# Transformer layer combining attention, a state-space branch and gated projections

A Trainium2 kernel in Tile, and a series of changes to it. Each change is traced through the code, then its result is given.

The kernel runs input projections, a state-space scan, eight-head attention, three stages (`s`) of eight Strassen-like units (`u`) with seven products each, and a final gate. TensorE multiplies operands split into high and low parts, VectorE, ScalarE and GpSimd split and combine tiles, and nearly all loads and stores go through the sync queue. Python generators registered with `bg` advance one step per `tick`, which fixes the code order of their instructions. Tiles of one tag share a fixed number of slots, and a slot is handed on only after every access to the tile that holds it. Thirty-one fillers multiply `w_proj` blocks by the `pT` table in `self.fx`, which sits in the `zz` and `t4` slots: four at `b >= NB`, 24 from `F_AT` and three in the first gate block.

## The inputs

The reference program's inputs, by name, type and shape:

~~~text
x: float32 [1, 1024, 2048]
p: float32 [1, 1, 1024, 256]
norm_mix: float32 [1, 2048]
w_in: float32 [1, 2048, 4608]
q_norm: float32 [1, 128]
k_norm: float32 [1, 128]
ssm_a_re: float32 [1, 2, 64, 64]
ssm_a_im: float32 [1, 2, 64, 64]
ssm_log_dt: float32 [1, 2, 64]
ssm_b_re: float32 [1, 2, 64, 64, 16]
ssm_b_im: float32 [1, 2, 64, 64, 16]
ssm_c_re: float32 [1, 2, 64, 16, 64]
ssm_c_im: float32 [1, 2, 64, 16, 64]
ssm_d: float32 [1, 1024]
w_glu: float32 [1, 1024, 2048]
b_glu: float32 [1, 2048]
w_out: float32 [1, 2048, 2048]
norm_ple: float32 [1, 2048]
w_ple_gate: float32 [1, 2048, 2048]
w_ple_proj: float32 [1, 256, 2048]
norm_final: float32 [2048]
~~~

## The kernel

This version passes the check below. Parts that the changes do not touch are left out, as marked.

~~~python
import math
from contextlib import ExitStack
import concourse.bass as bass
import concourse.tile as tile
from concourse import mybir
from concourse.masks import make_identity
from concourse._compat import with_exitstack
F32 = mybir.dt.float32
F32R = mybir.dt.float32r
I32 = mybir.dt.int32
ALU = mybir.AluOpType
AF = mybir.ActivationFunctionType
AX = mybir.AxisListType
SEQ = 1024
DM = 2048
KD = 16
HD = 128
NH = 8
NKV = 2
REP = NH // NKV
NG = 64
T = 8
C = 128
EPS = 1e-6
MAGIC = 12582912.0
# ... lines 26 to 30 left out
NPA, NPB = 60, 48
P_G, P_AR, P_AI, P_RHO, P_C = 0, 24, 40, 56, 57
P_E, P_W = 0, 24
class Lazy:
    def __init__(self, make):
        self.make, self.t = make, None
    def get(self):
        if self.t is None:
            self.t = self.make()
        return self.t
    def __getitem__(self, idx):
        return Lazy(lambda: self.get()[idx])
def ssm_params(nc, pool, are, aim, ldt, sgn, prm_a, prm_b):
    ops = []
    def g(a):
        return a.get() if isinstance(a, Lazy) else a
    def new(dt=F32):
        return Lazy(lambda: pool.tile([128, NG], dt, name="sp", tag="sp", bufs=28))
    def pair():
        return Lazy(lambda: pool.tile([128, 2, NG], F32, name="sq", tag="sq", bufs=10))
    def tt(a, b, op, out=None, eng=nc.vector):
        out = new() if out is None else out
        ops.append(lambda: eng.tensor_tensor(g(out), g(a), g(b), op))
        return out
    def mul(a, b, out=None):
        return tt(a, b, ALU.mult, out)
    def ts(a, s1, op0, s2=None, op1=None, out=None):
        out = new() if out is None else out
        if s2 is None:
            ops.append(lambda: nc.vector.tensor_scalar(g(out), g(a), s1, None, op0))
        else:
            ops.append(lambda: nc.vector.tensor_scalar(g(out), g(a), s1, s2, op0, op1))
        return out
    def stt(a, s, b, op0, op1, out=None):
        out = new() if out is None else out
        ops.append(lambda: nc.vector.scalar_tensor_tensor(g(out), g(a), s, g(b), op0, op1))
        return out
    def rnd(a):
        return ts(ts(a, MAGIC, ALU.add), -MAGIC, ALU.add)
    def horner(x, coefs):
        acc = ts(x, coefs[-1], ALU.mult)
        for c in coefs[-2::-1]:
            acc = stt(acc, c, x, ALU.add, ALU.mult)
        return acc
    def pow2(n):
        t = ts(n, 127.0, ALU.add, 8388608.0, ALU.mult)
        i = new(I32)
        ops.append(lambda: nc.vector.tensor_copy(g(i), g(t)))
        return Lazy(lambda: g(i).bitcast(F32))
    def exp_parts(x):
        n = rnd(ts(x, 1.0 / math.log(2.0), ALU.mult))
        r = stt(n, -LN2_HI, x, ALU.mult, ALU.add)
        r = stt(n, -LN2_LO, r, ALU.mult, ALU.add)
        p = horner(r, [1.0 / math.factorial(k) for k in range(1, 9)])
        n1 = ts(n, -126.0, ALU.max, 127.0, ALU.min)
        n2 = ts(tt(n, n1, ALU.subtract), -126.0, ALU.max, 127.0, ALU.min)
        return p, pow2(n1), pow2(n2)
    def both(a):
        return Lazy(lambda: g(a)[:, None, :].to_broadcast((128, 2, NG)))
    def cmul(a, b, eng=nc.vector):
        t1 = tt(a, both(b[:, 0]), ALU.mult, pair(), eng)
        t2 = tt(a, both(b[:, 1]), ALU.mult, pair(), eng)
        out = pair()
        tt(t1[:, 0], t2[:, 1], ALU.subtract, out[:, 0], eng)
        tt(t1[:, 1], t2[:, 0], ALU.add, out[:, 1], eng)
        return out
    def cols(part, j, step):
        return Lazy(lambda: prm_b.get()[part, :, j : j + step + 1 : step].rearrange("p g r -> p r g"))
    def copy(out, a, eng=nc.vector):
        ops.append(lambda: eng.tensor_copy(g(out), g(a)))
    def power(re, im, k, rot):
        pl = nc.gpsimd
        n = 1 << k
        if k == 0:
            ops.append(lambda: pl.memset(prm_a[:, :, re], 1.0))
            ops.append(lambda: pl.memset(prm_a[:, :, im], 0.0))
            for c, r in ((re, 0), (im, 1)):
                copy(prm_a[:, :, c + 1], rot[:, r], pl)
# ... lines 109 to 114 left out
        for o, x, op in ((0, 0, ALU.subtract), (1, 1, ALU.add)):
            tt(src[0], by[x], ALU.mult, t[0], pl)
            tt(src[1], by[1 - x], ALU.mult, t[1], pl)
            tt(t[0], t[1], op, dst[o], pl)
    x = ts(ldt, -250.0, ALU.max, 150.0, ALU.min)
    p, f1, f2 = exp_parts(x)
    dt = mul(stt(p, 1.0, f1, ALU.add, ALU.mult), f2)
    lre = ts(are, -1e-4, ALU.min)
    xa = ts(mul(lre, dt), -250.0, ALU.max)
    p, f1, f2 = exp_parts(xa)
# ... lines 125 to 153 left out
    for j in range(7):
# ... lines 155 to 158 left out
        if j < 6:
            rot = cmul(rot, rot, pl)
    ops.append(lambda: pl.tensor_scalar(prm_a[:, :, P_G : P_G + 8], prm_a[:, :, P_G + 16 : P_G + 24], -1.0, None, ALU.mult))
    lam = pair()
    l1 = tt(mul(em1, cs), cm1, ALU.add)
# ... lines 164 to 166 left out
    rden = new()
    ops.append(lambda: nc.vector.reciprocal(g(rden), g(den)))
    mul(tt(mul(l1, lre), mul(li, aim), ALU.add), rden, prm_a[:, :, P_C + 1])
    mul(tt(mul(li, lre), mul(l1, aim), ALU.subtract), rden, prm_a[:, :, P_C + 2])
# ... lines 171 to 173 left out
    mul(rho4, rho4, prm_a[:, :, P_RHO])
    ops.append("table a")
    e0 = pair()
    ops.append(lambda: nc.vector.memset(g(e0[:, 0]), 1.0))
    ops.append(lambda: nc.vector.memset(g(e0[:, 1]), 0.0))
    e = e0
    fw, bw = slice(0, 64), slice(64, 128)
    for n in range(T + 1):
        if n < T:
            for part, t in ((fw, T - 1 - n), (bw, n)):
                copy(cols(part, P_W + t, 8), e[part])
        if n > 0:
            c = cmul(e, conj)
            for part, t in ((fw, T - n), (bw, n - 1)):
                copy(cols(part, P_E + 8 + t, 8), c[part])
        if n < T:
            e = cmul(e, lam) if n else lam
    for a, b in ((P_E + 16, P_E), (P_W, P_W + 16), (P_W + 8, P_W + 8)):
        ops.append(lambda a=a, b=b: nc.vector.tensor_scalar(
            prm_b.get()[:, :, b : b + 8], prm_b.get()[:, :, a : a + 8], -1.0, None, ALU.mult))
    ops.append("table b")
    return ops
class Kernel:
    NBIG = 33
    BUFS = {
        "W": 2, "tab": 1, "E": 1, "WT": 1, "r1": 1, "r2": 1, "vr": 1, "z": 1,
        "tz": 2, "tq": 2, "zz": 1, "t4": 1,
    }
    XRAW = ("tz", "tq", "zz", "t4")
    CYCLE = ("W", "W", "tab", "E", "WT", "r1", "r2", "vr", "z")
    W_DMA, W_SPLIT = 4, 2
    SSM_PERIOD = 13
    F_AT = (
        {(0, 0, i) for i in (1, 2, 4, 5)}
        | {(s, 7, i) for s in range(3) for i in (3, 4, 5, 6)}
        | {(s, 0, i) for s in range(1, 3) for i in (0, 1, 2, 4)}
    )
    def __init__(self, ctx, tc, ins, out):
        self.tc, self.nc, self.ctx = tc, tc.nc, ctx
        self.i, self.out = ins, out
        def pool(name, **kw):
            return ctx.enter_context(tc.tile_pool(name=name, **kw))
        self.const = pool("const", bufs=1)
        self.big = pool("big", bufs=self.NBIG)
        self.wp = pool("wp", bufs=4)
        self.sm = pool("sm", bufs=1)
        self.ps = pool("ps", bufs=1, space=bass.MemoryType.PSUM)
        self.dr = pool("dr", bufs=1, space=bass.MemoryType.DRAM)
        self.ncyc = 0
        self.bgs, self.fq, self.nt, self.paced = [], [], 0, False
    def bg(self, gen):
        self.bgs.append(gen)
    def tick(self):
        self.nt += 1
        for g in list(self.bgs):
            try:
                next(g)
            except StopIteration:
                self.bgs.remove(g)
        if self.fq and self.fq[0][0] <= self.nt and (not self.paced or self.nt % 5 != 4):
            self.fill(*self.fq.pop(0)[1:])
    def drain(self):
        while self.bgs or self.fq:
            self.tick()
    def b4(self, name, shape=(128, SEQ), dt=F32):
        return self.big.tile(list(shape), dt, name=name, tag="big")
    def t2k(self, tag, shape=(128, 512), dt=F32):
        pool = self.sm if tag in self.XRAW else self.sp
        return pool.tile(list(shape), dt, name=tag, tag=tag, bufs=self.BUFS[tag])
    def cyc(self, tags=CYCLE):
        self.ncyc += 1
        return self.t2k(tags[(self.ncyc - 1) % len(tags)])
    def psA(self, name):
        return self.ps.tile([128, SEQ], F32, name=name, tag="A", bufs=2)
    def psC(self, name, shape=(128, 512)):
        return self.ps.tile(list(shape), F32, name=name, tag="C", bufs=4)
    @staticmethod
    def half(h):
        return slice(512 * h, 512 * h + 512)
    def split(self, H, L, src, scale=None):
        nc = self.nc
        if scale is None:
            nc.scalar.copy(H, src)
            nc.vector.tensor_tensor(L, src, H.bitcast(F32), ALU.subtract)
        else:
            nc.scalar.activation(H, src, AF.Copy, scale=scale)
            nc.vector.scalar_tensor_tensor(L, src, scale, H.bitcast(F32), ALU.mult, ALU.subtract)
    def split_pool(self, H, L, src):
        nc = self.nc
        nc.gpsimd.tensor_copy(H, src)
        nc.gpsimd.tensor_tensor(L, src, H.bitcast(F32), ALU.subtract)
# ... lines 265 to 280 left out
    def colsum(self, sqs):
        pc = self.psC("cs")
        for i, sq in enumerate(sqs):
            for b in range(4):
                c, s = 4 * i + b, slice(128 * b, 128 * b + 128)
                self.nc.tensor.matmul(pc[:, c : c + 1], sq[:, s], self.ones[:, 0:1], start=True, stop=True)
        return pc[:, 0 : 4 * len(sqs)]
    def spread(self, cols):
        dg = self.t2k("tq", (128, 4, 128))
        for b in range(4):
            self.nc.vector.tensor_scalar(dg[:, b], self.ident, cols[:, b : b + 1], None, ALU.mult)
        return dg.rearrange("p b c -> p (b c)")
    def rows(self, dg):
        pc = self.psC("bc")
        self.nc.tensor.matmul(pc, self.ones, dg, start=True, stop=True)
        return pc
    def w_plan(self):
        q = []
        def tile_(w, nk):
            q.extend((w[:, 128 * j : 128 * min(j + 4, nk)], min(4, nk - j)) for j in range(0, nk, 4))
        w_in = self.i["w_in"]
        first = self.order[:2]
        for j in range(4):
            for kind, n in first:
                q.append((w_in[self.COL[kind] + n, :, self.half(j)], 4))
        for kind, n in self.order[2:]:
            tile_(w_in[self.COL[kind] + n], KD)
        self.w_end = len(q)
        for hf in range(2):
            for n in range(16):
                tile_(self.i["w_gate"][n], 16)
                if (hf, n) == (1, 15):
                    tile_(self.i["w_proj"][n], 2)
        self.wq = q
        self.w_raw, self.w_hl = [], []
        self.wi = 0
    def w_dma(self):
        src, k = self.wq[len(self.w_raw)]
        raw = self.wp.tile([128, 512], F32, name="wraw", tag="wraw", bufs=3)
        self.nc.sync.dma_start(raw[:, : k * 128], src)
        self.w_raw.append(raw)
    def w_split(self):
        n = len(self.w_hl)
        k = self.wq[n][1]
        H = self.wp.tile([128, 4, 128], F32R, name="wH", tag="wH", bufs=4)
        L = self.wp.tile([128, 4, 128], F32R, name="wL", tag="wL", bufs=4)
        self.split(H[:, :k], L[:, :k], self.w_raw[n].rearrange("p (k m) -> p k m", m=128)[:, :k])
        self.w_raw[n] = None
        self.w_hl.append((H, L))
    def w_next(self):
        n = self.wi
        while len(self.w_raw) < min(n + self.W_DMA + 1, self.w_end):
            while len(self.w_hl) < len(self.w_raw) - 2:
                self.w_split()
            self.w_dma()
        while len(self.w_hl) < min(n + self.W_SPLIT + 1, self.w_end):
            self.w_split()
        self.wi += 1
# ... lines 339 to 341 left out
    def sw_plan(self):
# ... lines 343 to 347 left out
        ):
            for pr in pairs:
                self.su.append([w[n][:, 128 * k : 128 * k + 512] for n in pr for k in (k0, k0 + 4)])
        self.sr, self.shl, self.sg = {}, {}, 0
    def sw_dma(self, u, blocks):
        if u < len(self.su):
            for j in blocks:
                r = self.bk.tile([128, 512], F32, name="sraw", tag="sraw", bufs=5)
                self.nc.sync.dma_start(r, self.su[u][j])
                self.sr[u, j] = r
    def sw_sum(self, u, o, a, b, op):
        if o not in self.sr and isinstance(o[1], str):
            self.sr[o] = self.wp.tile([128, 512], F32, name="wraw", tag="wraw", bufs=3)
        eng = self.nc.vector if 18 <= u < 23 else self.nc.gpsimd
        eng.tensor_tensor(self.sr[o], self.sr[a], self.sr[b], op)
    def sw_prep(self, g):
# ... lines 364 to 368 left out
        H = self.wp.tile([128, 4, 128], F32R, name="wH", tag="wH", bufs=4)
        L = self.wp.tile([128, 4, 128], F32R, name="wL", tag="wL", bufs=4)
# ... lines 371 to 395 left out
    def sw_next(self):
        g = self.sg
        self.sg += 1
        for j in range(g, g + 4):
            if j not in self.shl:
                self.sw_prep(j)
        return self.shl.pop(g)
    def consts(self):
        nc, c = self.nc, self.const
        self.vec = c.tile([128, 80], F32, name="vec")
# ... lines 406 to 412 left out
        self.ident = c.tile([128, 128], F32, name="ident")
        make_identity(nc, self.ident)
        self.ones = c.tile([128, 128], F32, name="ones")
        nc.gpsimd.memset(self.ones, 1.0)
        self.dT = c.tile([64, NG], F32, name="dT")
        self.rope_t = c.tile([128, 2, 64], F32, name="rope_t")
        self.rq = c.tile([128, NH * T], F32, name="rq")
        self.rqs = c.tile([128, NH * T], F32, name="rqs")
        self.rk = c.tile([128, T], F32, name="rk")
        self.ev = c.tile([128, T], F32, name="ev")
        self.xsq = c.tile([128, SEQ], F32, name="xsq")
    def scratch(self):
        def d(name, shape=(128, SEQ)):
            return self.dr.tile(list(shape), F32, name=name)
# ... lines 427 to 442 left out
    def x_dma(self, k):
        if k >= KD:
            return
        xt = self.xp.tile([128, SEQ], F32, name="xraw", tag="xraw", bufs=5)
        for s in [self.half(0), self.half(1)] if k == 0 else [slice(0, SEQ)]:
            self.nc.sync.dma_start(xt[:, s], self.i["xT"][k][:, s])
        self.xraw.append(xt)
    def x_split(self, k):
        H = self.b4(f"hH{k}", dt=F32R)
        L = self.b4(f"hL{k}", dt=F32R)
        self.hH.append(H)
        self.hL.append(L)
        for s in [self.half(0), self.half(1)] if k == 0 else [slice(0, SEQ)]:
            self.split(H[:, s], L[:, s], self.xraw[k][:, s], self.g_mix[:, k : k + 1])
    def x_sq(self, k):
# ... lines 458 to 463 left out
        sq = self.xp.tile([128, SEQ], F32, name="xq", tag="xq", bufs=2)
# ... lines 465 to 479 left out
    def mm_k(self, ps, w, kk, k):
        nc = self.nc
        H, L = w
# ... lines 483 to 489 left out
    def psA2(self, name):
        t = self.psA(name)
        return [t[:, 0:512], t[:, 512:1024]]
# ... lines 493 to 502 left out
    def evac(self, ps, h):
        z = self.t2k("tz")
        self.nc.vector.tensor_tensor(z, ps[h], self.rstd[:, self.half(h)], ALU.mult)
        return z, self.half(h)
    def fin_u(self, j, ps):
        for h in range(2):
            z, s = self.evac(ps, h)
            yield
            self.nc.sync.dma_start(
                self.d_u[j][4 * h : 4 * h + 4].rearrange("t f c -> f t c"), z.rearrange("p (t c) -> p t c", t=4)
            )
    def fin_gate(self, dst, ps):
        for h in range(2):
            z, s = self.evac(ps, h)
            self.nc.scalar.activation(z, z, AF.Silu)
            yield
            yield
            self.nc.sync.dma_start(dst[:, s], z)
    def fin_ga(self, j, ps):
        return self.fin_gate(self.d_ga[j], ps)
    def fin_gs(self, j, ps):
        return self.fin_gate(self.d_gs[j], ps)
# ... lines 525 to 541 left out
    def rope_ap(self, which, p, h):
        n = p.stop - p.start
        if p.start < 64:
            return self.rope_t[p, which, 0:16][:, None, :, None].to_broadcast((n, 4, 16, 8))
        a = self.rope_t[p, which, 32 * h : 32 * h + 32].rearrange("p (t j) -> p t j", t=4)
        return a[:, :, None, :].to_broadcast((n, 4, 16, 8))
    def rope(self, z, dst):
        nc = self.nc
        def v4(a):
            return a.rearrange("p (t b j) -> p t b j", t=4, j=8)
# ... lines 552 to 611 left out
    def params(self, pool):
        nc = self.nc
        src = {}
        for k in ("a_re", "a_im", "ldt"):
            src[k] = pool.tile([128, NG], F32, name=k)
# ... lines 617 to 619 left out
        sgn = pool.tile([128, 1], F32, name="sgn")
        nc.gpsimd.memset(sgn[0:64], 1.0)
        nc.gpsimd.memset(sgn[64:128], -1.0)
        def table(cols):
            return pool.tile([128, NG, cols], F32, name="prm", tag="prm", bufs=1)
# ... lines 625 to 639 left out
    def ssm_load(self, b):
        sm, nc = self.sp, self.nc
        gs = slice(2 * b, 2 * b + 2)
        pa = sm.tile([128, 2, NPA], F32, name="pa", tag="pa", bufs=2)
        nc.sync.dma_start(pa, self.d_pa[:, gs])
        pb = sm.tile([128, 2, NPB], F32, name="pb", tag="pb", bufs=2)
        nc.sync.dma_start(pb, self.d_pb[:, gs])
        bc = sm.tile([128, 2, 4, 16], F32, name="bc", tag="bc", bufs=2)
        nc.sync.dma_start(bc, self.i["bc"][:, gs])
        return pa, pb, bc
    def ssm_outer(self, dst, xr, xi, p1, p2):
        gp = self.nc.gpsimd
        tmp = self.sp.tile([128, 2, 16, 16], F32, name="ot", tag="ot", bufs=1)
# ... lines 653 to 657 left out
    def ssm_E(self, b, pa, pb, bc):
        nc, gp, sm = self.nc, self.nc.gpsimd, self.sp
        bb = sm.tile([128, 2, 2, 16], F32, name="bb", tag="bb", bufs=1)
        bt = sm.tile([128, 2, 2, 16], F32, name="bt", tag="ot", bufs=1)
# ... lines 662 to 674 left out
        E = self.t2k("E", (128, 2, 2, 128))
        self.ssm_outer(E, bb[:, :, 0], bb[:, :, 1], pb[:, :, P_E + 8 : P_E + 24], pb[:, :, P_E : P_E + 16])
        return E
    def ssm_W(self, b, pa, pb, bc):
        sm, nc = self.sp, self.nc
        W = self.t2k("W", (128, 2, 2, 128))
# ... lines 681 to 689 left out
        d0 = sm.tile([128, 2, C], F32, name="d0", tag="d0", bufs=1)
# ... lines 691 to 693 left out
    def ssm_WT(self, E):
# ... lines 695 to 699 left out
        WT = self.t2k("WT", (128, 2, 2, 128))
        nc.scalar.copy(WT, tr)
        return WT
    def ssm_U(self, b):
        U = self.sp.tile([128, 2, C], F32, name="U", tag="U", bufs=2)
        j, g0 = b // 4, (b % 4) * 32
        for g in range(2):
            self.nc.sync.dma_start(U[:, g, :], self.d_u[j][:, g0 + 16 * g : g0 + 16 * g + 16, :])
        return U
    def ssm(self):
# ... lines 710 to 714 left out
        E = self.ssm_E(0, *ld[0])
        Wn = self.ssm_W(0, *ld[0])
        U = self.ssm_U(0)
        for _ in range(9):
            yield
        WT = self.ssm_WT(E)
# ... lines 721 to 723 left out
        def f(a):
            return a.rearrange("p g c -> p (g c)")
        def f4(a):
            return a.rearrange("p r (g c) -> p r g c", c=C)
        for b in range(nb):
# ... lines 729 to 731 left out
            V = self.psC("V", sh)
# ... lines 733 to 748 left out
            N = 2 * C
# ... lines 750 to 764 left out
            k0 = sm.tile([16, 2, 16], F32, name="k0", tag="k0", bufs=1)
# ... lines 766 to 770 left out
            ks = sm.tile([48, 2, T, 16], F32, name="ks", tag="ks", bufs=1)
# ... lines 772 to 774 left out
            if b + 1 < nb:
                E = self.ssm_E(b + 1, *ld[(b + 1) % 2])
# ... lines 777 to 781 left out
            S = self.t2k("vr", sh)
# ... lines 783 to 788 left out
            kd = self.dr.tile([16, 2, 240], F32, name="kd", tag="kd", bufs=3)
# ... lines 790 to 794 left out
            M = sm.tile([128, 2, 128], F32, name="M", tag="M", bufs=1)
# ... lines 796 to 805 left out
            if b + 1 < nb:
                WT = self.ssm_WT(E)
# ... lines 808 to 812 left out
            Y = self.psC("Y", (128, 2, C))
# ... lines 814 to 819 left out
            ys = sm.tile([128, 2, C], F32, name="ys", tag="ys", bufs=1)
# ... lines 821 to 826 left out
            if b + 1 < nb:
                U = Un
    def load_split(self, name, src, raw, pool=False):
        H, L = self.b4(name + "H", dt=F32R), self.b4(name + "L", dt=F32R)
# ... lines 831 to 841 left out
    def load_ga(self, h):
        ga = self.b4(f"ga{h}")
        self.nc.sync.dma_start(ga, self.d_ga[h])
        self.att[f"ga{h}"] = ga
    def attn_scores(self, b):
# ... lines 847 to 850 left out
        S = self.psA(f"S{h}_{t}")
# ... lines 852 to 860 left out
        mx = sm.tile([128, 4], F32, name="mx", tag="mx", bufs=6)
        return S, mx, col
    def attn_max(self, S, mx, col):
        nc = self.nc
        nc.vector.reduce_max(mx[:, 0:1], S, axis=AX.X)
        nc.vector.tensor_tensor(mx[:, 1:2], mx[:, 0:1], self.rq[:, col : col + 1], ALU.mult)
    def attn_exp(self, S, mx, col):
        P = self.b4(f"P{col}")
        self.nc.scalar.activation(
            P, S, AF.Exp, bias=mx[:, 1:2], scale=self.rqs[:, col : col + 1], accum_out=mx[:, 2:3]
        )
        return P, mx
    def attn_norm(self, P, mx):
        nc = self.nc
        nc.scalar.activation(P[:, 512:1024], P[:, 512:1024], AF.Copy, scale=mx[:, 3:4])
        nc.vector.tensor_scalar(P[:, 0:512], P[:, 0:512], mx[:, 3:4], None, ALU.mult)
    def attn_tr(self, P, PT, bi):
        nc = self.nc
        for hf in range(2):
# ... lines 880 to 882 left out
            H, L = PT[hf]
# ... lines 884 to 886 left out
    def attn_pv(self, o, PT, h, hf):
        nc = self.nc
        vH, vL = self.att[f"v{h // REP}"]
        H, L = PT[hf]
# ... lines 891 to 904 left out
    def attn_next(self, h):
        if h % REP == 0:
            yield from self.load_split(f"k{h // REP}", self.d_k[h // REP], "zz", True)
            yield from self.load_split(f"v{h // REP}", self.d_v[h // REP], "t4", True)
        yield from self.load_split(f"q{h}", self.d_q[h], "zz" if h % 2 else "t4", True)
        self.load_ga(h)
    def attention(self):
        nc = self.nc
        NB = NH * T
        P, PT = {}, {}
# ... lines 915 to 952 left out
    def hl(self, name):
        return self.b4(name, (128, 2, 512), F32R)
    def put(self, X, key, src, gain=None, pool=False, wait=6):
        x = self.hl("st")
        self.nc.sync.dma_start(x[:, 1].bitcast(F32), src)
        self.fq.append((self.nt + wait, X, key, x, gain, pool))
    def fill(self, X, key, x, gain, pool):
        if pool:
            self.split_pool(x[:, 0], x[:, 1], x[:, 1].bitcast(F32))
        else:
            self.split(x[:, 0], x[:, 1], x[:, 1].bitcast(F32), gain)
        X[key] = (x[:, 0], x[:, 1])
# ... lines 965 to 977 left out
    def t_make(self, s, src, four, k_wait, lag):
        gp = self.nc.gpsimd
        def src_parts(a, n):
            return [a] if n == 1 else [a[:, self.half(0)], a[:, self.half(1)]]
        for k in range(4):
            two = four()
            for i in range(2):
                for t, s_ in zip(two[i], src_parts(src[k + 4 * i], len(two[i]))):
                    self.nc.sync.dma_start(t, s_)
            b = [x for p in two for t in p for x in ([t] if len(p) == 2 else [t[:, self.half(0)], t[:, self.half(1)]])]
            for _ in range(k_wait):
                yield
            gp.tensor_tensor(b[0], b[1], b[0], ALU.subtract)
            yield
            gp.tensor_tensor(b[1], b[3], b[1], ALU.subtract)
            yield
            gp.tensor_tensor(b[3], b[3], b[0], ALU.subtract)
            yield
            gp.tensor_tensor(b[2], b[2], b[3], ALU.subtract)
            for _ in range(lag):
                yield
            for i in range(2):
                for t, d_ in zip(two[i], src_parts(self.d_t[s][k][i], len(two[i]))):
                    self.nc.sync.dma_start(d_, t)
    def four_cyc(self):
        return [[self.cyc(), self.cyc()] for _ in range(2)]
    def four_sm(self):
        return [[self.t2k(tag, (128, SEQ))] for tag in ("zz", "t4")]
    def put_product(self, X, i, s, src, share=False, **kw):
        for k in range(4):
            a = {
                0: src[k][:, 0:512],
                1: src[k + 4][:, 0:512],
                2: self.d_t[s][k][1][:, 512:1024],
                3: self.d_t[s][k][0][:, 512:1024],
                4: self.d_t[s][k][0][:, 0:512],
                5: src[k + 4][:, 512:1024],
                6: self.d_t[s][k][1][:, 0:512],
            }[i]
            if share:
                kw["pool"] = (4 * i + k) % 7 == 6
            self.put(X, (i, k), a, **kw)
    def unit(self, s, u, X, thread, nxt, hook):
        nc = self.nc
        for i in range(7):
            H, L = self.sw_next()
            ps = self.psC("pr")
            for k in range(4):
                while (i, k) not in X:
                    assert self.fq
                    self.tick()
                x = X[i, k]
                nc.tensor.matmul(ps, H[:, k], x[0], start=(k == 0), stop=False)
                nc.tensor.matmul(ps, H[:, k], x[1], start=False, stop=False)
                nc.tensor.matmul(ps, L[:, k], x[0], start=False, stop=(k == 3))
                self.tick()
            thread.send(ps)
            if i == 3 and nxt is not None:
                next(nxt)
            hook(i)
            if (s, u, i) in self.F_AT:
                self.filler()
    def later(self, n, *dmas):
        for _ in range(n):
            yield
        for dst, src in dmas:
            self.nc.sync.dma_start(dst, src)
    def u_glu(self, n):
        nc = self.nc
        h0, h1 = self.half(0), self.half(1)
        bv, bg = self.b_glu[:, n : n + 1], self.b_glu[:, n + 8 : n + 9]
        def v(x):
            return x.rearrange("p (t c) -> p t c", t=4)
        def rev(x):
            return v(x)[:, ::-1, :]
        gs = self.bk.tile([128, SEQ], F32, name="cx", tag="cx", bufs=4)
# ... lines 1054 to 1070 left out
        def half_1():
            yield
            nc.scalar.activation(g1, g1, AF.Sigmoid, bias=bg)
            yield
            nc.gpsimd.tensor_tensor(v(g1), v(g1), rev(gs[:, h1]), ALU.mult)
            for _ in range(5):
                yield
            nc.vector.tensor_tensor(v(gs[:, h1]), rev(u1), rev(g1), ALU.mult)
        def half_0():
            yield
            nc.scalar.activation(u2, u2, AF.Sigmoid, bias=bg)
            yield
            yield
# ... lines 1084 to 1086 left out
            nc.sync.dma_start(self.d_ms[n], gs)
        self.bg(half_1())
        ps = yield
        nc.vector.tensor_tensor(u1, ps, u1, ALU.add)
        ps = yield
        nc.vector.tensor_tensor(u2, ps, u2, ALU.add)
        self.bg(half_0())
        yield
    def u_out(self, m, src, dst, sq):
# ... lines 1096 to 1098 left out
        for j in range(2):
            t = self.bk.tile([128, SEQ], F32, name="cx", tag="cx", bufs=4)
            nc.sync.dma_start(t, src[2 * m + j])
            r.append(t)
        def add(x, h, u):
            nc.gpsimd.tensor_tensor(x[:, h], x[:, h], u, ALU.add)
        def done(x, h, ps):
            self.bg(close(x, h, ps))
        def close(x, h, ps):
            for _ in range(3):
# ... lines 1109 to 1114 left out
            acc = self.xsq[:, h]
            if m == 0 and x is r[0 if h is h0 else 1]:
                nc.scalar.activation(acc, x[:, h], AF.Square)
            else:
# ... lines 1119 to 1135 left out
        ps = yield
        nc.vector.tensor_tensor(u1, ps, u1, ALU.add)
        add(r[0], h1, u1)
        done(r[1], h1, ps)
        ps = yield
        done(r[0], h1, ps)
        self.bg(self.later(8, (dst[2 * m], r[0])))
        ps = yield
        done(r[1], h0, ps)
        self.bg(self.later(8, (dst[2 * m + 1], r[1])))
        yield
    def f_table(self, hf):
        self.fx = None
        x = [self.t2k(tag, (128, 2, 512), F32R) for tag in ("zz", "t4")]
        for k in range(2):
            raw = self.bk.tile([128, 512], F32, name="po", tag="po", bufs=1)
            self.nc.sync.dma_start(raw, self.i["pT"][k][:, self.half(hf)])
            for _ in range(4):
                yield
            self.split(x[k][:, 0], x[k][:, 1], raw)
            raw = None
            yield
        self.fx = x
    def f_dma(self):
        if self.fn < 31:
            self.fraw = self.bk.tile([128, 256], F32, name="fR", tag="fR", bufs=1)
            self.nc.sync.dma_start(self.fraw, self.i["w_proj"][self.fn % 16])
            self.fn += 1
    def f_split(self):
        if self.fi < 31:
            H, L = (self.bk.tile([128, 2, 128], F32R, name=t, tag=t, bufs=1) for t in ("fH", "fL"))
            self.split(H, L, self.fraw.rearrange("p (k m) -> p k m", m=128))
            self.fw, self.fraw = (H, L), None
    def f_start(self):
        self.f_dma()
        for _ in range(5):
            yield
        self.f_split()
        yield
        self.f_dma()
    def f_end(self, n, ps):
        yield
        o = self.bk.tile([128, 512], F32, name="po", tag="po", bufs=1)
        self.nc.scalar.copy(o, ps)
        self.f_split()
        yield
        self.f_dma()
        yield
        self.nc.sync.dma_start(self.d_pp[n % 16][:, self.half(n // 16)], o)
    def filler(self):
        n = self.fi
        (H, L), self.fw = self.fw, None
        ps = self.pp_ps[:, self.half(n % 2)]
        for k in range(2):
            x = self.fx[k]
            self.nc.tensor.matmul(ps, H[:, k], x[:, 0], start=(k == 0), stop=False)
            self.nc.tensor.matmul(ps, H[:, k], x[:, 1], start=False, stop=False)
            self.nc.tensor.matmul(ps, L[:, k], x[:, 0], start=False, stop=(k == 1))
            if k == 0:
                self.tick()
        self.fi += 1
        del H, L
        self.bg(self.f_end(n, ps))
        self.tick()
    def mm_half(self, ps, nk, xs, each=None):
        nc = self.nc
        for k in range(nk):
            if k % 4 == 0:
                H, L = self.w_next()
            while k not in xs:
                assert self.bgs or self.fq
                self.tick()
            x = xs[k]
            nc.tensor.matmul(ps, H[:, k % 4], x[0], start=(k == 0), stop=False)
            nc.tensor.matmul(ps, H[:, k % 4], x[1], start=False, stop=False)
            nc.tensor.matmul(ps, L[:, k % 4], x[0], start=False, stop=(k == nk - 1))
            if k % 2:
                self.tick()
                if each:
                    each(k)
# ... lines 1216 to 1226 left out
    def fin_g(self, hf, n, pg, pp, ho, hp, acc):
# ... lines 1228 to 1230 left out
        nc.scalar.activation(t, t, AF.Sigmoid)
        last = hf == 1 and n == 15
        if last:
            nc.scalar.activation(self.rk[:, 0:1], self.ones[:, 0:1], AF.Sqrt)
# ... lines 1235 to 1244 left out
        else:
            s2 = self.t2k("tq")
            nc.scalar.activation(s2, hp, AF.Square)
            nc.gpsimd.tensor_tensor(acc, acc, s2, ALU.add)
        if hf == 1 and n % 3 == 2:
            nc.scalar.activation(hp, hp, AF.Copy, scale=self.g_fin[:, n : n + 1])
    def finish(self, hf, hs, acc):
# ... lines 1252 to 1270 left out
        for n in range(16):
            g = self.g_fin[:, n : n + 1]
            if hf == 1 and n % 3 == 2:
                nc.gpsimd.tensor_tensor(hs[n], hs[n], acc, ALU.mult)
            else:
                nc.vector.scalar_tensor_tensor(hs[n], hs[n], g, r if hf == 1 else acc, ALU.mult, ALU.mult)
            if hf == 0:
                self.bg(self.later(4, (self.out[n][:, self.half(hf)], hs[n])))
                yield
                yield
# ... lines 1281 to 1283 left out
    def p_load(self, hf, pT):
        raw = []
        for k in range(2):
            t = self.bk.tile([128, 512], F32, name="cx", tag="cx", bufs=4)
            self.nc.sync.dma_start(t, self.i["pT"][k][:, self.half(hf)])
            raw.append(t)
        yield
        yield
        for k in range(2):
            H, L = (self.bk.tile([128, 512], F32R, name="sraw", tag="sraw", bufs=5) for _ in range(2))
            self.split(H, L, raw[k])
            pT[k] = (H, L)
            yield
    def put_h(self, hg, hf, ks, wait=4):
        for k in ks:
            self.put(hg, k, self.d_h[k][:, self.half(hf)], self.g_ple[:, k : k + 1], wait=wait)
    def gate(self, hf, hg, nhg):
        nc = self.nc
        sl = self.half(hf)
        hs, pT = [], {}
        if hf == 1:
            acc = self.t2k("t4")
            self.bg(self.p_load(hf, pT))
        for n in range(16):
            if n % 2 == 0:
# ... lines 1309 to 1311 left out
            x = self.bk.tile([128, 2, 512], F32, name="cx", tag="cx", bufs=4)
            nc.sync.dma_start(x[:, 0], self.d_h[n][:, sl])
            if not last and (hf, n) != (0, 0):
                nc.sync.dma_start(x[:, 1], self.d_pp[n][:, sl])
            if hf == 0 and n == 0:
                self.bg(self.h_rstd())
            if hf == 0 and 12 <= n < 15:
                self.put_h(nhg, 1, range(3 * n - 36, 3 * n - 33))
            if hf == 0 and n == 15:
                self.mm_half(pg, 16, hg, lambda k: k < 15 and self.put_h(nhg, 1, [9 + k // 2], wait=3))
            elif (hf, n) == (0, 0):
                self.mm_half(pg, 16, hg, lambda k: self.fi < 31 and k % 4 == 1 and self.filler())
                nc.sync.dma_start(x[:, 1], self.d_pp[n][:, sl])
                self.fx = None
                acc = self.t2k("zz")
            else:
                self.mm_half(pg, 16, hg)
            pp = x[:, 1]
            if last:
                pp = self.psC("pp")
                self.mm_half(pp, 2, pT)
            hs.append(hp[:, n % 2])
            self.bg(self.fin_g(hf, n, pg, pp, x[:, 0], hs[n], acc))
        if hf == 1:
            self.drain()
        self.bg(self.finish(hf, hs, acc))
    def back(self, X):
        xT = [self.i["xT"][n] for n in range(KD)]
        stages = [
            (self.d_y2, self.u_glu),
            (self.d_o, lambda m: self.u_out(m, xT, self.d_p, False)),
            (self.d_ms, lambda m: self.u_out(m, self.d_p, self.d_h, True)),
        ]
# ... lines 1345 to 1349 left out
        for n, (s, u, thread) in enumerate(units):
            def hook(i):
                if n == 0 and i == 0:
                    self.put_product(X, 6, 0, self.d_y2)
                if u < 7:
                    if u == 6 and i == 6:
                        if s < 2:
                            self.put_product(nX, 0, s + 1, stages[s + 1][0])
                        else:
                            self.w_end = len(self.wq)
                            self.w_dma()
                            self.put_h(hg, 0, range(5))
                elif s < 2:
                    if i < 6:
                        self.put_product(nX, i + 1, s + 1, stages[s + 1][0], wait=8, share=True)
                else:
                    if i < 2:
                        if i == 1:
                            self.w_dma()
                            self.w_dma()
                        self.put_h(hg, 0, range(5 + 4 * i, 9 + 4 * i), wait=8)
                    elif i == 2:
                        self.put_h(hg, 0, [13], wait=8)
                    elif i == 5:
                        for _ in range(2):
                            self.w_split()
            if u == 1 and s < 2:
                self.bg(self.t_make(s + 1, stages[s + 1][0], self.four_sm, 14, 8))
            if u == 6:
                self.bg(self.f_table(min(s, 1)))
            elif u == 1:
                self.fx = None
            self.unit(s, u, X, thread, units[n + 1][2] if n + 1 < len(units) else None, hook)
            if u == 7:
                X, nX = nX, {}
        self.paced = False
        while self.bgs:
            self.tick()
        self.put_h(hg, 0, [14, 15], wait=3)
        nhg = {}
        self.gate(0, hg, nhg)
        assert self.fi == 31
        self.gate(1, nhg, None)
    COL = {"q": 0, "k": 8, "v": 10, "ga": 12, "u": 20, "gs": 28}
# ... lines 1394 to 1400 left out
    def run(self):
# ... lines 1402 to 1407 left out
        xpool = self.tc.tile_pool(name="xp", bufs=1)
# ... lines 1409 to 1431 left out
        prm_pool = self.tc.tile_pool(name="prm", bufs=1)
# ... lines 1433 to 1437 left out
        for k in range(KD):
# ... lines 1439 to 1441 left out
            if k == 10:
                self.bg(params)
            if k == 1:
                self.bg(self.x_rstd())
            if k == 8:
                for n in range(2):
                    self.bg(getattr(self, "fin_" + self.order[n][0])(self.order[n][1], first[n]))
            self.tick()
        self.bg(getattr(self, "fin_" + kind)(j, third))
        self.W_DMA, self.W_SPLIT = 5, 3
        attn = self.attention()
        for i, (kind, j) in enumerate(self.order[3:]):
            if i == 5:
                assert params not in self.bgs
                prm_pool.__exit__(None, None, None)
                ssm_pool = self.tc.tile_pool(name="ssm", bufs=1)
                self.sp = ssm_pool.__enter__()
                self.Bm = []
                for n in range(2):
                    t = self.sp.tile([128, 2, 2, 48], F32, name=f"Bm{n}", tag=f"Bm{n}")
                    self.nc.gpsimd.memset(t, 0.0)
                    self.Bm.append(t)
                self.ssm_gen = self.ssm()
                self.bg(self.ssm_gen)
            if i == len(self.order) - 4:
                assert self.ssm_gen not in self.bgs
                self.bg(self.attn_first())
                self.bg(self.y_prep((6, 7), [self.b4("y6"), self.b4("y7")]))
            elif i >= len(self.order) - 7:
                m = 2 * (i - len(self.order) + 7)
                self.bg(self.y_prep((m, m + 1), [self.t2k("zz", (128, SEQ)), self.t2k("t4", (128, SEQ))]))
            self.inproj(kind, j, at={13: attn} if i == len(self.order) - 4 else {})
        self.drain()
        X = {}
        NB = NH * T
        for b in attn:
            if b == NB - 5:
                self.fn = self.fi = 0
                self.bg(self.f_start())
            elif b >= NB:
                if b == NB:
                    self.pp_ps = self.psA("pp_ps")
                    self.hp_ps = self.psA("hp_ps")
                self.filler()
            if b == 3:
                tm = self.t_make(0, self.d_y2, self.four_cyc, 4, 4)
                self.bg(tm)
            elif b == NB - 6:
                assert tm not in self.bgs
                ssm_pool.__exit__(None, None, None)
                self.bk = self.ctx.enter_context(self.tc.tile_pool(name="bk", bufs=1))
                self.put_product(X, 0, 0, self.d_y2, pool=True, wait=2)
                self.sw_dma(0, range(4))
                self.bg(self.f_table(0))
            elif b == NB - 4 or b == NB - 2:
                self.put_product(X, (b - NB + 6) // 2, 0, self.d_y2, pool=True, wait=2)
            elif b == NB:
                self.put_product(X, 3, 0, self.d_y2, wait=2)
            elif b == NB + 1:
                self.put_product(X, 4, 0, self.d_y2, wait=2)
            elif b == NB + 2:
                self.sw_prep(0)
            elif b == NB + 3:
                self.sw_prep(1)
        self.put_product(X, 5, 0, self.d_y2, wait=6)
        self.back(X)
        self.drain()
@with_exitstack
def kernel_body(ctx: ExitStack, tc: tile.TileContext, ins: dict, out: bass.AP):
    with tc.manual_schedule():
        Kernel(ctx, tc, ins, out).run()
def layout(inputs):
    import numpy as np
    a = {k: np.asarray(v) for k, v in inputs.items()}
    def tok(m):
        d = m.shape[-1]
        return m.reshape(C, T, d).transpose(2, 1, 0).reshape(d // 128, 128, SEQ)
    def w(m):
        k, n = m.shape
        return m.reshape(k // 128, 128, n // 128, 128).transpose(2, 1, 0, 3).reshape(n // 128, 128, k)
    def vec(v):
        return v.reshape(-1, 128).T
    def st(m):
        return m.transpose(0, 2, 1).reshape(128, NG)
    r = {}
    r["xT"] = tok(a["x"][0])
    r["pT"] = tok(a["p"][0, 0])
    r["w_in"] = w(a["w_in"][0])
    r["w_glu"] = w(a["w_glu"][0])
    r["w_out"] = w(a["w_out"][0])
    r["w_gate"] = w(a["w_ple_gate"][0])
    r["w_proj"] = w(a["w_ple_proj"][0])
    r["vec"] = np.concatenate(
        [
# ... lines 1536 to 1562 left out
def unlayout(o):
    import numpy as np
    return np.ascontiguousarray(o.reshape(DM, T, C).transpose(2, 1, 0).reshape(1, SEQ, DM))
_INS = ["xT", "pT", "w_in", "w_glu", "w_out", "w_gate", "w_proj", "vec", "dT", "a_re", "a_im", "ldt", "bc", "rope"]
def kernel(**inputs):
# ... lines 1568 to 1571 left out
    laid = layout(inputs)
    nc = _bacc.Bacc("TRN2", target_bir_lowering=False, num_devices=1)
    arrays, aps = {}, {}
    for name in _INS:
        arr = laid[name]
        arrays[f"in_{name}_dram"] = arr
        aps[name] = nc.dram_tensor(
            f"in_{name}_dram", arr.shape, _mybir.dt.from_np(arr.dtype), kind="ExternalInput"
        ).ap()
    out = nc.dram_tensor("out_0_dram", (KD, 128, SEQ), _mybir.dt.float32, kind="ExternalOutput").ap()
# ... lines 1582 to 1586 left out
~~~

## The check

Each version is built for the chip and then run in the instruction-level simulator with its race detector on. The run must end, and the outputs must be finite and agree with the reference within bounds. A version can fail by a data race (a PSUM bank conflict among them), a semaphore race, a deadlock, NaN or inf, wrong values, a read of memory that it has not written, or a refusal by the build. The simulator fills memory that was never written with NaN and refuses most reads of bytes that still belong to an earlier tile. Tile gives a tile its slot at its first write; tiles of one tag take their slots in the order in which the code first writes them, while other ready work may be reordered; a deadlock over slots is found when the kernel is built.

## Change 1, to the kernel above

~~~diff
--- before.py
+++ after.py
@@ -1322,7 +1322,6 @@
             elif (hf, n) == (0, 0):
                 self.mm_half(pg, 16, hg, lambda k: self.fi < 31 and k % 4 == 1 and self.filler())
                 nc.sync.dma_start(x[:, 1], self.d_pp[n][:, sl])
-                self.fx = None
                 acc = self.t2k("zz")
             else:
                 self.mm_half(pg, 16, hg)
@@ -1375,10 +1374,8 @@
                             self.w_split()
             if u == 1 and s < 2:
                 self.bg(self.t_make(s + 1, stages[s + 1][0], self.four_sm, 14, 8))
-            if u == 6:
-                self.bg(self.f_table(min(s, 1)))
-            elif u == 1:
-                self.fx = None
+            if u == 6 and s > 0:
+                self.bg(self.f_table(s - 1))
             self.unit(s, u, X, thread, units[n + 1][2] if n + 1 < len(units) else None, hook)
             if u == 7:
                 X, nX = nX, {}
~~~

The change drops the `f_table` call in the first stage, makes the later two load halves 0 and 1, and removes both `self.fx = None` statements in `gate` and `back`. Two things are to be checked: whether every `filler` read of the `zz` and `t4` tiles in `self.fx` precedes `t_make`'s reuse of those slots, and whether the `pT` half in `self.fx` equals `n // 16` at every `filler`.

`BUFS` gives `zz` and `t4` one slot each, and `f_table(0)` at `b == NB - 6` fills both. Fillers 0 to 7 run before unit 1 of stage 0, 8 to 11 in (0, 7) and 12 to 15 in (1, 0). Stage 0 loads no table now, so all sixteen read the first tiles. `t_make` starts at `u == 1` of stage 0, and its first `self.nc.sync.dma_start(t, s_)` writes a new `zz` tile.

That load waits for every access to the old tile, filler 10's matmuls included. Filler 10's weights are loaded by `f_dma` in filler 8's `f_end`, during unit 7, behind `t_make`'s load on the sync queue. The Trainium skill's "DMA: Bandwidth & Descriptors" places a DMA's wait on the issuing sequencer. So `t_make` waits for filler 10, filler 10 for its weights, and those stand behind `t_make`.

The half is a second fault: stage 1 loads half 0, while fillers 16 to 23 have `n // 16 == 1`. The circle comes first, at the build.

Verdict: it deadlocks.

Result: the version deadlocked.

~~~text
DeadlockException: Deadlock detected!
Tile zz_12480 (needed by I-12482, InstDMACopy from kernel.py::986) is waiting for a slot of tag 'zz' (without tag= or offset=, a tile's tag is its name) of pool 'sm' (bufs=1); all of that tag's slots are held by zz_11735.
If the tiles on a line above must be live at the same time, raise bufs= for their tag or give some of them another tag.
  line 1579, in kernel: with _tile.TileContext(nc) as tc:
~~~

## Change 2, to the kernel above

~~~diff
--- before.py
+++ after.py
@@ -1147,13 +1147,13 @@
     def f_table(self, hf):
         self.fx = None
         x = [self.t2k(tag, (128, 2, 512), F32R) for tag in ("zz", "t4")]
+        raw = self.bk.tile([128, 2, 512], F32, name="cx", tag="cx", bufs=4)
         for k in range(2):
-            raw = self.bk.tile([128, 512], F32, name="po", tag="po", bufs=1)
-            self.nc.sync.dma_start(raw, self.i["pT"][k][:, self.half(hf)])
-            for _ in range(4):
-                yield
-            self.split(x[k][:, 0], x[k][:, 1], raw)
-            raw = None
+            self.nc.sync.dma_start(raw[:, k], self.i["pT"][k][:, self.half(hf)])
+        for _ in range(6):
+            yield
+        for k in range(2):
+            self.split(x[k][:, 0], x[k][:, 1], raw[:, k])
             yield
         self.fx = x
     def f_dma(self):
@@ -1476,6 +1476,7 @@
         NB = NH * T
         for b in attn:
             if b == NB - 5:
+                self.bg(self.f_table(0))
                 self.fn = self.fi = 0
                 self.bg(self.f_start())
             elif b >= NB:
@@ -1492,7 +1493,6 @@
                 self.bk = self.ctx.enter_context(self.tc.tile_pool(name="bk", bufs=1))
                 self.put_product(X, 0, 0, self.d_y2, pool=True, wait=2)
                 self.sw_dma(0, range(4))
-                self.bg(self.f_table(0))
             elif b == NB - 4 or b == NB - 2:
                 self.put_product(X, (b - NB + 6) // 2, 0, self.d_y2, pool=True, wait=2)
             elif b == NB:
~~~

The change loads both `pT` blocks in `f_table` into one `cx` tile instead of successive `po` tiles, and starts the first `f_table` at `NB - 5`. Two things are to be checked: whether `raw` gets its `cx` slot at `u == 6` without needing a `u_out` store issued after its own load, and whether `self.fx` is set before the `filler` at `b == NB`.

In stage 1 `next(nxt)` at `i == 3` starts the next unit's `u_out`, which takes two `cx` tiles. When unit 6 begins, units 5 and 6 hold all four slots. Unit 5's stores sit in `self.later(8, ...)`, which emits on its ninth tick: the one for `r[0]` is registered after product 5, the one for `r[1]` after product 6. Product 6 has four ticks, so the stores fall on ticks 5 and 9 of unit 6.

`f_table` emits the first load of `raw` on tick 1 of unit 6, on the same sync queue. By the Trainium skill's "DMA: Bandwidth & Descriptors" its wait is taken on the issuing sequencer. The load waits for a slot of unit 5, that slot waits for its store, and the store stands behind the load.

For the first call, `self.fx` is now set on the ninth resumption, where it was the eleventh, and the start moves one step later. No `u_out` tile exists then, so that timing plays no part in the circle that stage 1 closes.

Verdict: it deadlocks.

Result: the version deadlocked.

~~~text
DeadlockException: Deadlock detected!
Tile cx_14891 (needed by I-14892, InstDMACopy from kernel.py::1152) is waiting for a slot of tag 'cx' (without tag= or offset=, a tile's tag is its name) of pool 'bk' (bufs=4); all of that tag's slots are held by cx_14646, cx_14648, cx_14808, cx_14810.
If the tiles on a line above must be live at the same time, raise bufs= for their tag or give some of them another tag.
  line 1582, in kernel: with _tile.TileContext(nc) as tc:
~~~

## Change 3, to the kernel above

~~~diff
--- before.py
+++ after.py
@@ -1145,15 +1145,14 @@
         self.bg(self.later(8, (dst[2 * m + 1], r[1])))
         yield
     def f_table(self, hf):
-        self.fx = None
         x = [self.t2k(tag, (128, 2, 512), F32R) for tag in ("zz", "t4")]
+        raw = self.bk.tile([128, 2, 512], F32, name="cx", tag="cx", bufs=4)
         for k in range(2):
-            raw = self.bk.tile([128, 512], F32, name="po", tag="po", bufs=1)
-            self.nc.sync.dma_start(raw, self.i["pT"][k][:, self.half(hf)])
-            for _ in range(4):
-                yield
-            self.split(x[k][:, 0], x[k][:, 1], raw)
-            raw = None
+            self.nc.sync.dma_start(raw[:, k], self.i["pT"][k][:, self.half(hf)])
+        for _ in range(6):
+            yield
+        for k in range(2):
+            self.split(x[k][:, 0], x[k][:, 1], raw[:, k])
             yield
         self.fx = x
     def f_dma(self):
~~~

The change loads both `pT` blocks in `f_table` into one `cx` tile instead of successive `po` tiles, and drops the `self.fx = None` at its start. Two things are to be checked: whether `raw` gets its `cx` slot at `u == 6` without needing a `u_out` store issued after its own load, and whether the earlier `zz` and `t4` tiles are released before `f_table` writes new ones.

`u_out` takes two of the four `cx` tiles per unit, and `next(nxt)` starts it at `i == 3` of the unit before. At the start of unit 6 in stage 1, two tiles belong to unit 5 and two to unit 6. Unit 5's last two sends register `self.later(8, ...)` for `r[0]` and `r[1]`, each of which issues its store on the ninth tick. Four ticks pass in product 6, so five and nine remain for unit 6.

`f_table` is registered before unit 6 and emits the load into `raw` on that unit's first tick. This fifth `cx` tile needs a slot of unit 5. The sync sequencer blocks on that load, and both stores that would free such a slot follow on the same queue. Load, slot and store wait in a circle.

The other place holds. `self.fx = None` remains at `u == 1`, and release goes by accesses anyway. `t_make` needs four rounds of 25 yields, so its last stores come on tick 101, within the 112 ticks of units 1 to 4.

Verdict: it deadlocks.

Result: the version deadlocked.

~~~text
DeadlockException: Deadlock detected!
Tile cx_14891 (needed by I-14892, InstDMACopy from kernel.py::1151) is waiting for a slot of tag 'cx' (without tag= or offset=, a tile's tag is its name) of pool 'bk' (bufs=4); all of that tag's slots are held by cx_14646, cx_14648, cx_14808, cx_14810.
If the tiles on a line above must be live at the same time, raise bufs= for their tag or give some of them another tag.
  line 1581, in kernel: with _tile.TileContext(nc) as tc:
~~~

## Change 4, to the kernel above

~~~diff
--- before.py
+++ after.py
@@ -1377,8 +1377,6 @@
                 self.bg(self.t_make(s + 1, stages[s + 1][0], self.four_sm, 14, 8))
             if u == 6:
                 self.bg(self.f_table(min(s, 1)))
-            elif u == 1:
-                self.fx = None
             self.unit(s, u, X, thread, units[n + 1][2] if n + 1 < len(units) else None, hook)
             if u == 7:
                 X, nX = nX, {}
~~~

The change removes the branch in `back` that sets `self.fx` to `None` at `u == 1`, so the name stays bound until the next `f_table`. Two things are to be checked: whether the `zz` and `t4` slots are released for `t_make`'s `four_sm` tiles while `self.fx` is still bound, and whether no `filler` reads the old `self.fx` once `t_make` has taken those slots.

In stage 0 the table's `zz` and `t4` tiles are written by `self.split` and read by fillers 0 to 7, the last at (0, 0, 5). `t_make` is registered at `u == 1` and first loads its `four_sm` tiles on a tick of unit 1. A slot is released when all accesses to its tile are done, and a bound `self.fx` is no access. All eight fillers' matmuls and their weight loads stand earlier in the code, so `t_make`'s load waits for nothing behind it. In stage 1 the last filler before `t_make` is at (1, 0, 4), with the same order.

The next fillers are at `u == 7`, from `i == 3`. `f_table`, registered at `u == 6`, sets `self.fx = None` on its first tick and `self.fx = x` on its eleventh; unit 6 has 28 ticks. Every filler at `u == 7` thus reads the new table. `t_make`'s four rounds of 25 yields end on tick 101, inside units 1 to 4, before the new table takes the slots. Stage 2 runs no `t_make`.

Verdict: it passes the check.

Result: the version passed the check.

## Change 5, to the kernel above

~~~diff
--- before.py
+++ after.py
@@ -204,7 +204,7 @@
     W_DMA, W_SPLIT = 4, 2
     SSM_PERIOD = 13
     F_AT = (
-        {(0, 0, i) for i in (1, 2, 4, 5)}
+        {(0, 0, i) for i in (1, 3, 5)}
         | {(s, 7, i) for s in range(3) for i in (3, 4, 5, 6)}
         | {(s, 0, i) for s in range(1, 3) for i in (0, 1, 2, 4)}
     )
~~~

The change runs three fillers in the first unit of the first stage, at steps 1, 3 and 5, where four ran at steps 1, 2, 4 and 5. Two things are to be checked: whether the `pT` half in `self.fx` equals `n // 16` at every later `filler`, and whether `self.fi` still reaches 31 within the `filler` calls of `gate(0, hg, nhg)`.

Four fillers run at `b >= NB`, n = 0 to 3. Unit (0, 0) now runs three, n = 4 to 6. Unit (0, 7) runs 7 to 10 and unit (1, 0) runs 11 to 14, all with half 0 in `self.fx`. At `u == 6` of stage 1, `self.f_table(min(s, 1))` loads half 1, and unit (1, 7) opens with n = 15. There `n // 16` is 0, so the table and the index disagree.

Filler 15 multiplies `w_proj` block 15 by the second token half, and `f_end` stores the product to `self.d_pp[15]` at `self.half(0)`. `gate` with `hf == 0`, `n == 15` loads exactly that into `x[:, 1]`, so output features 1920 to 2047 of the first token half use the wrong tokens.

The count still closes: (1, 7) runs 15 to 18, (2, 0) 19 to 22, (2, 7) 23 to 26. In the first gate block `k % 4 == 1` holds at k = 1, 5, 9 and 13, giving 27 to 30. `assert self.fi == 31` passes, and the misplaced product reaches the output unnoticed.

Verdict: it gives wrong values.

Result: the version gave wrong values.

~~~text
output 0 (1, 1024, 2048): relative error 4.196e-02 (under 2e-2 is asked for); farthest at (0, 0, 2019): -9.480698585510254 for 2.906569242477417
~~~
